# A change to a kernel

A Trainium2 kernel in Tile. Each change is traced through the code before it is run; then its result is given, and at the end why.

## The inputs

From the reference program:

~~~python
D_MODEL = 2048
BATCH = 1
SEQ = 256
DEPTH = 2
N_META = 16
BLOCK = 128
FRONT_PAD = (-N_META) % BLOCK
N_A_LAYERS = DEPTH // 2
N_B_LAYERS = DEPTH - N_A_LAYERS
RWKV_HEAD = 64
RWKV_HEADS = D_MODEL // RWKV_HEAD
LORA_DECAY = 96
LORA_ICLR = 96
LORA_VRES = 64
LORA_GATE = 256
SB_HEAD = 128
SB_HEADS = D_MODEL // SB_HEAD
D_FF = -(-8 * D_MODEL // (3 * 256)) * 256
RMS_EPS = 1e-6
GN_EPS = 64e-5
kernel_name = 'hybrid_rwkv7_stickbreaking_yoco'
_drawn_inputs = setup_inputs
def setup_inputs(seed: int = 0) -> dict:
    key = jax.random.key(seed)
    ks = iter(jax.random.split(key, 48))
    f32 = jnp.float32
    def nrm(shape, scale):
        return jax.random.normal(next(ks), shape, f32) * scale
    def unif(shape, lo, hi):
        return jax.random.uniform(next(ks), shape, f32, lo, hi)
    D, F, NA, NB = D_MODEL, D_FF, N_A_LAYERS, N_B_LAYERS
    d_in = D ** -0.5
    d_out = D ** -0.5 * (2 * DEPTH) ** -0.5
    return {
        'x': nrm((BATCH, SEQ, D), 1.0),
        'meta_tokens': nrm((N_META, D), 1.0),
        'mix_norm_g': 1.0 + nrm((DEPTH, D), 0.02),
        'ffn_norm_g': 1.0 + nrm((DEPTH, D), 0.02),
        'ffn_w_gate': nrm((DEPTH, D, F), d_in),
        'ffn_w_up': nrm((DEPTH, D, F), d_in),
        'ffn_w_down': nrm((DEPTH, F, D), F ** -0.5 * (2 * DEPTH) ** -0.5),
        'rwkv_mu': unif((NA, 6, D), 0.0, 1.0),
        'rwkv_w_r': nrm((NA, D, D), d_in),
        'rwkv_w_k': nrm((NA, D, D), d_in),
        'rwkv_w_v': nrm((NA, D, D), d_in),
        'rwkv_w_o': nrm((NA, D, D), d_out),
        'rwkv_dec_w0': unif((NA, D), -6.0, -1.0),
        'rwkv_dec_w1': nrm((NA, D, LORA_DECAY), d_in),
        'rwkv_dec_w2': nrm((NA, LORA_DECAY, D), 0.1 * LORA_DECAY ** -0.5),
        'rwkv_a_w0': nrm((NA, D), 0.1),
        'rwkv_a_w1': nrm((NA, D, LORA_ICLR), d_in),
        'rwkv_a_w2': nrm((NA, LORA_ICLR, D), 0.1 * LORA_ICLR ** -0.5),
        'rwkv_g_w1': nrm((NA, D, LORA_GATE), d_in),
        'rwkv_g_w2': nrm((NA, LORA_GATE, D), LORA_GATE ** -0.5),
        'rwkv_k_k': 0.85 + nrm((NA, D), 0.02),
        'rwkv_k_a': 1.0 + nrm((NA, D), 0.02),
        'rwkv_r_k': nrm((NA, RWKV_HEADS, RWKV_HEAD), 0.1),
        'rwkv_gn_w': 1.0 + nrm((NA, D), 0.02),
        'rwkv_gn_b': nrm((NA, D), 0.02),
        'rwkv_v_w0': 1.0 + nrm((NA - 1, D), 0.1),
        'rwkv_v_w1': nrm((NA - 1, D, LORA_VRES), d_in),
        'rwkv_v_w2': nrm((NA - 1, LORA_VRES, D), 0.1 * LORA_VRES ** -0.5),
        'kv_norm_g': 1.0 + nrm((D,), 0.02),
        'sb_w_k': nrm((D, D), d_in),
        'sb_w_v': nrm((D, D), d_in),
        'sb_k_gain': 1.0 + nrm((SB_HEAD,), 0.02),
        'sb_w_q': nrm((NB, D, D), d_in),
        'sb_q_gain': 1.0 + nrm((NB, SB_HEAD), 0.02),
        'sb_w_o': nrm((NB, D, D), d_out),
    }
def setup_inputs(seed=0):
    import zlib
    import numpy as np
    out = dict(_drawn_inputs(seed))
    spreads = {}
    factors = {'mix_norm_g': 5.106,
     'ffn_norm_g': 40.744,
     'rwkv_dec_w1': 64.0,
     'rwkv_dec_w2': 64.0,
     'rwkv_a_w0': 4.422,
     'rwkv_a_w1': 4.77,
     'rwkv_a_w2': 4.758,
     'rwkv_k_k': 200.0,
     'rwkv_k_a': 8.0,
     'rwkv_gn_w': 200.0,
     'rwkv_gn_b': 200.0,
     'kv_norm_g': 200.0,
     'sb_k_gain': 200.0,
     'sb_q_gain': 200.0,
     'rwkv_dec_w0': 3.689}
    for name, (base, spread) in spreads.items():
        noise = np.random.default_rng([zlib.crc32(name.encode()), seed]).standard_normal(out[name].shape)
        drawn = base * np.exp(spread * noise) if base else spread * noise
        out[name] = jnp.asarray(drawn.astype(out[name].dtype))
    for name, factor in factors.items():
        out[name] = (out[name] * factor).astype(out[name].dtype)
    return out
~~~

## The kernel

This version passes the check below. Parts that the changes do not touch are left out, as marked.

~~~python
# ... lines 1 to 5 stand in the diff
import concourse.tile as tile
from concourse import mybir
from concourse.bass_utils import run_bass_kernel_spmd
F32 = mybir.dt.float32
F32R = mybir.dt.float32r
AF = mybir.ActivationFunctionType
ALU = mybir.AluOpType
PSUM = bass.MemoryType.PSUM
D = 2048
NK = D // 128
META = 16
SEQ = 256
T = META + SEQ
F = 5632
NQ = 4
FB = F // 128 // NQ
HD = 64
C = 64
NCH = 4
RMS_EPS = 1e-6
GN_EPS = 64e-5
DEC_C = -math.exp(-0.5)
VEC = ["mu0", "mu1", "mu2", "mu3", "mu4", "mu5", "dec_w0", "a_w0", "k_k", "k_a", "r_k",
       "gn_w", "gn_b", "g_mix0", "g_ffn0", "g_kv", "g_mix1", "g_ffn1"]
NV = len(VEC) * NK + 2
CONST = {}
ALIAS = {"kk": "ld", "rs20": "L", "rs21": "Q", "rk": "Q", "Ah": "Tn", "Mp": "Ys", "sq": "ta"}
NRAW = 4
NWHL = 6
G0 = 4
NWX = 10
NSQ = 3
RSTEP = 4
NXL = 7
LEAD = 4
PSTEP = 8
NHEAD = 4
NTAIL = 2
NWARM = 8
KHEAD = 12
ASTRIDE = 2
ASTEP = 4
BUFS = {n: 2 for n in "ARV BK AR0 G An Tt X BV0 Tn Ys Rh S KV0 WV0 y bv hs rn".split()}
BUFS.update(bv=3, pe=6)
def _consts():
    cols = []
    pos = 0
    def put(name, a):
        nonlocal pos
        a = np.asarray(a, np.float32).reshape(128, -1)
        CONST[name] = (pos, a.shape[1])
        cols.append(a)
        pos += a.shape[1]
    p = np.arange(128)
    i64 = np.arange(64)
    blk = (p[:, None] // 64 == p[None, :] // 64).astype(np.float32)
# ... lines 62 to 71 left out
    i16 = np.arange(META)
    m0 = np.zeros((128, 2, META))
    for h in (0, 64):
        for r in (0, 32):
            m0[h + r:h + r + META, 0] = i16[:, None] < i16[None, :]
            m0[h + r:h + r + META, 1] = i16[:, None] <= i16[None, :]
# ... lines 78 to 89 left out
    reset[META::C] = 0
# ... lines 91 to 96 left out
    q = np.arange(SEQ) + META
# ... lines 98 to 112 left out
class Builder:
# ... lines 114 to 119 left out
    def dump(self, name, kt, ap):
        if name in self.dbg:
            n = ap.shape[1]
            self.nc.sync.dma_start(self.dbg[name][kt * 128:kt * 128 + ap.shape[0], :n], ap)
# ... lines 124 to 129 left out
    def vec(self, name, k):
        if name in VEC:
            i = VEC.index(name) * NK + k
            return self.vecs[:, i:i + 1]
        i = self.dvec[name] + k
        return self.dv[:, i:i + 1]
    def weights(self, src, nk, m):
        return [w for part in self.parts(src, nk, m) for w in part]
    def parts(self, src, nk, m):
        nc = self.nc
        step = max(1, 512 // m)
        for j0 in range(0, nk, 2 * step):
# ... lines 142 to 144 left out
            for k0 in range(j0, j1, step):
                k1 = min(j1, k0 + step)
                n = (k1 - k0) * m
# ... lines 148 to 151 left out
                    hi = self.whl.tile([128, n], F32R, name="whi", tag="whi")
                    lo = self.whl.tile([128, n], F32R, name="wlo", tag="wlo")
                part = raw[:, (k0 - j0) * m:(k1 - j0) * m]
                nc.scalar.copy(hi, part)
                nc.vector.tensor_tensor(lo, part, hi.bitcast(F32), ALU.subtract)
                yield [(hi[:, k * m:(k + 1) * m], lo[:, k * m:(k + 1) * m]) for k in range(k1 - k0)]
# ... lines 158 to 174 left out
    def scaled(self, dst, out, rs):
        V, n = self.nc.vector, dst.shape[1]
# ... lines 177 to 181 left out
        V.tensor_tensor(dst, out[:, :n], c, ALU.add)
        V.tensor_tensor(dst, dst, rs, ALU.mult)
    def added(self, h, out):
        n = h.shape[1]
        for c in range(0, out.shape[1], n):
            self.nc.vector.tensor_tensor(h, h, out[:, c:c + n], ALU.add)
# ... lines 188 to 190 left out
        hi = self.whl.tile([128, n], F32R, name="whi", tag="whi")
# ... lines 192 to 236 left out
    def build(self):
        tc, nc = self.tc, self.nc
        with ExitStack() as ctx:
            cp = ctx.enter_context(tc.tile_pool(name="cp", bufs=1))
            self.xs1 = ctx.enter_context(tc.tile_pool(name="xs1", bufs=NK))
            self.whl = ctx.enter_context(tc.tile_pool(name="whl", bufs=NWHL))
# ... lines 243 to 245 left out
            self.rstd_p = ctx.enter_context(tc.tile_pool(name="rstd", bufs=1))
            self.pmm = ctx.enter_context(tc.tile_pool(name="pmm", bufs=2, space=PSUM))
            self.pbank = ctx.enter_context(tc.tile_pool(name="pbank", bufs=1, space=PSUM))
# ... lines 249 to 257 left out
            with ExitStack() as c2:
# ... lines 259 to 261 left out
                self.tp = c2.enter_context(tc.tile_pool(name="tp", bufs=3))
                self.hp = c2.enter_context(tc.tile_pool(name="hp", bufs=NK))
                self.xs2 = c2.enter_context(tc.tile_pool(name="xs2b", bufs=NK))
                self.kr = c2.enter_context(tc.tile_pool(name="kr", bufs=NK))
# ... lines 266 to 275 left out
                self.ffn(1, META)
# ... lines 277 to 285 left out
    def vectors(self):
# ... lines 287 to 294 left out
        nc.vector.memset(self.dv[:, b + 4:b + 5], -math.log(2.0))
        self.lhalf = self.dv[:, b + 4:b + 5]
        self.eps = self.dv[:, b:b + 1]
        self.gneps = self.dv[:, b + 1:b + 2]
# ... lines 299 to 305 left out
        nc.vector.tensor_scalar(self.dv[:, 2 * NK:3 * NK], v16("k_a"), -1.0, 2.0,
                                ALU.mult, ALU.add)
# ... lines 308 to 310 left out
        nc.vector.tensor_scalar(self.dv[:, 3 * NK:9 * NK], self.vecs[:, 0:6 * NK], -1.0, 1.0,
                                ALU.mult, ALU.add)
# ... lines 313 to 318 left out
    def time_mix(self):
        tc, nc, a = self.tc, self.nc, self.a
        hid = self.tc.tile_pool(name="hid", bufs=1)
        self.hid_ctx = ExitStack()
# ... lines 323 to 326 left out
        self.kp = self.hid_ctx.enter_context(tc.tile_pool(name="kp", bufs=NK))
        self.dram = self.hid_ctx.enter_context(
            tc.tile_pool(name="dr", bufs=2, space=bass.MemoryType.DRAM))
        self.l2 = self.hid_ctx.enter_context(
            tc.tile_pool(name="l2", bufs=2, reuse_waits="tile"))
# ... lines 332 to 334 left out
        with ExitStack() as ctx:
            sp = ctx.enter_context(tc.tile_pool(name="sp", bufs=1, reuse_waits="tile"))
# ... lines 337 to 339 left out
            zero = sp.tile([128, 4, 2, 2, 64], F32, name="zero", tag="X", bufs=BUFS["X"])
            zero = zero.rearrange("p a b c t -> p (a b c t)")[:, :325]
            nc.gpsimd.memset(zero, 0.0)
            for i in range(2):
                st = {}
                for n, w in (("B0", 64), ("V0", 64), ("SC0", 128)):
                    st[n] = sp.tile([128, w], F32, name=f"{n}_{i}", tag=f"{n}_{i}")
# ... lines 347 to 352 left out
            self.blk = [sp.tile([128, 128], F32R, name="blk", tag=f"blk{i}") for i in range(2)]
            for t, n in zip(self.blk, ("blk", "blk64")):
                nc.scalar.copy(t, self.cst(n))
            self.P = sp.tile([128, 17 + 65 * NCH], F32, name="P", tag="P")
            nc.gpsimd.memset(self.P[:, 0:1], 1.0)
            nc.gpsimd.memset(self.P[:, 17:].rearrange("p (c t) -> p c t", t=65)[:, :, 0:1], 1.0)
            with tc.manual_schedule(engines={mybir.EngineType.PE, mybir.EngineType.SP}):
                self.scan(sp)
# ... lines 361 to 363 left out
    def prologue(self, hid):
        tc, nc, a = self.tc, self.nc, self.a
        V, A = nc.vector, nc.scalar
        with ExitStack() as ctx:
            x0 = ctx.enter_context(tc.tile_pool(name="x0", bufs=NK))
# ... lines 369 to 381 left out
            for k in range(0, NK, 2):
                sq = x0.tile([128, 2 * T], F32, name="sq", tag="hl")
                A.activation(sq, self.x2[k // 2], AF.Square)
                s2 = xtile()
                V.tensor_tensor(s2, sq[:, :T], sq[:, T:], ALU.add)
# ... lines 387 to 391 left out
            rn = self.rstd_p.tile([128, T], F32, name="rstdt", tag="rstdt")
            A.activation(r, ms, AF.Ln, bias=self.eps)
            A.activation(r, r, AF.Exp, scale=-0.5)
            V.tensor_tensor(rn, r, r, ALU.mult)
            V.scalar_tensor_tensor(rn, ms, RMS_EPS, rn, ALU.add, ALU.mult)
            V.scalar_tensor_tensor(rn, rn, -3.0, r, ALU.add, ALU.mult)
            def mixed(i, k, out):
                u = pt.tile([128, T], F32, name="u", tag="u", bufs=NSQ)
                A.mul(u, hn[k][:, :T], self.vec(f"mu{i}", k))
                V.scalar_tensor_tensor(out, hn[k][:, 1:], self.vec(f"om{i}", k), u, ALU.mult, ALU.add)
# ... lines 402 to 424 left out
            for k in range(NK):
                V.memset(hn[k][:, 0:1], 0.0)
                V.scalar_tensor_tensor(hn[k][:, 1:], xx[k], self.vec("mg0", k), rn, ALU.mult,
# ... lines 428 to 441 left out
            def key_out(m, ps):
                kt = self.kp.tile([128, T], F32, name="kt", tag="kp")
                A.copy(kt, ps)
                self.dump("k", m, kt)
                self.k.append(kt)
                s2 = xtile() if m < NK - 1 else self.rstd_p.tile([128, T], F32, name="s2",
                                                                 tag="rstdt")
                A.activation(s2, kt, AF.Square, scale=self.vec("k_k", m))
# ... lines 450 to 477 left out
            def key_norm(i, t):
                rk = hid.tile([32, T], F32, name="rk", tag="rk")
                t2 = self.rstd_p.tile([128, T], F32, name="kqr", tag="rstdt")[:32]
                A.activation(rk, t, AF.Ln)
                A.activation(rk, rk, AF.Exp, scale=-0.5)
                self.newton(rk, t, 0.0, t2)
                nc.sync.dma_start(self.rkd[16 * i:16 * i + 16], rk[:16])
# ... lines 485 to 497 left out
            def rest():
# ... lines 499 to 533 left out
                for j in range(2):
                    g = xtile()
                    A.activation(g, bk[5, j][:, :T], AF.Tanh, scale=0.5)
                    V.tensor_scalar(g, g, 0.5, 0.5, ALU.mult, ALU.add)
# ... lines 538 to 552 left out
        tick = 0
        p = 0
        while gens or p < NK:
            if p == NK and tail:
                gens.append(tail)
                tail = None
            if p < NK and tick >= p * stride:
                gens.append(make(p))
                p += 1
            for g in list(gens):
                if next(g, 0) == 0:
                    gens.remove(g)
            tick += 1
    def rstd_of(self, ms):
        nc = self.nc
        r = self.rstd_p.tile([128, T], F32, name="rstd", tag="rstd")
        n = ms.shape[1]
        t = self.rstd_p.tile([128, T], F32, name="rstdt", tag="rstdt")
        nc.scalar.activation(r[:, :n], ms, AF.Ln, bias=self.eps)
        nc.scalar.activation(r[:, :n], r[:, :n], AF.Exp, scale=-0.5)
        self.newton(r[:, :n], ms, RMS_EPS, t[:, :n])
        return r[:, :n]
    def newton(self, r, x, eps, t):
        V = self.nc.vector
        V.tensor_tensor(t, r, r, ALU.mult)
        V.scalar_tensor_tensor(t, x, eps, t, ALU.add, ALU.mult)
# ... lines 579 to 585 stand in the diff
        next(stream)
        def fill(k):
            left[0] += k
            while left[0] >= 1:
                left[0] -= 1
                next(stream, 0)
        def two(d):
            return [pairs[p] for p in (2 * d, 2 * d + 1)] if 0 <= d < NK // 2 else []
        def nth(x, i):
            return x[i] if x else None
        self.latest = None
        self.load_low(None, pairs[0])
        for d in range(-2, NK // 2):
            A, B, C, N = two(d), two(d + 1), two(d + 2), two(d + 3)
            f = fill if C else lambda k: fill(k * 7 / 8)
            self.split_low(nth(A, 0), nth(C, 0), self.latest)
            self.load_low(nth(A, 1), nth(C, 1))
            if d == -2:
                C[0].lora(4, 5)
                f(12)
                pop, head_sq, key_max, key_norm = self.late_keys
                head_sq(*pop())
                late = key_max(1)
                f(28)
                self.split_low(None, C[1], self.steps[-1])
                self.load_low(None, N[0])
                C[1].lora(0, 1)
                f(24)
                continue
            for x in A:
                x.states()
            for c in range(1, 5):
                for x in A:
                    x.step(c)
                if not B:
                    fill(1)
                elif c < 3:
                    B[c - 1].neg()
                elif c == 3:
                    if not A:
                        f(6)
                    for x in B:
                        x.chunk0()
            for x in B:
                x.scores()
            if B:
                self.diagonals(B)
            f(6 if A else 2)
            if B:
                B[0].bonus()
            for x in B:
                x.tokens()
            if A:
                A[0].square()
                A[0].variance()
            f(2)
            if B:
                B[1].bonus()
            if A:
                A[1].square()
# ... lines 646 to 670 stand in the diff
                x.left(16)
            f(5)
            if C:
                C[1].lora(0, 1)
            for x in B:
                x.right(16)
            f(5)
            for x in B:
                x.left(32)
            f(5)
            for x in B:
                x.right(32)
            if d == -1:
                key_norm(1, late)
            f(5)
            for x in B:
                x.apply()
            f(5)
            for x in B:
                x.trans()
            f(5)
        fill(100)
    def load_low(self, A, C):
        if not (A or C):
            return
        nc, a = self.nc, self.a
        self.low = self.l2.tile([128, 512], F32, name="w2", tag="w2", bufs=2)
        if C:
            p = C.p
            nc.sync.dma_start(self.low[:, :256], a["lora2"][p][:, :256])
            C.rn = C.t272("rn")
            nc.sync.dma_start(C.rn, self.rkd[2 * p:2 * p + 2].unsqueeze(1).to_broadcast([2, 64, T]))
        if A:
            nc.sync.dma_start(self.low[:, 256:], a["lora2"][A.p][:, 256:512])
    def split_low(self, A, C, after):
        c = slice(0 if C else 256, 512 if A else 256)
        h = self.l2.tile([128, 512], F32R, name="w2h", tag="w2h", bufs=1)
        l = self.l2.tile([128, 512], F32R, name="w2l", tag="w2l", bufs=1)
        hi = self.nc.scalar.copy(h[:, c], self.low[:, c])
        if after:
            nosync = mybir.DependencyInfo(mybir.DependencyClass.NoSync, mybir.DependencyReason.DATA)
            self.tc.add_manual_dep(hi.ins, after.ins.name, nosync,
                                   reason="weights that land late")
        self.nc.vector.tensor_tensor(l[:, c], self.low[:, c], h[:, c].bitcast(F32), ALU.subtract)
        for x, o, r in (C, 0, 96), (A, 256, 128):
            if x:
                x.w2 = [(h[:r, i:i + 128], l[:r, i:i + 128]) for i in (o, o + 128)]
    def bank(self, i, name):
        return self.pbank.tile([128, 512], F32, name=name, tag=f"b{i}")
    def in_step(self, op):
        nosync = mybir.DependencyInfo(mybir.DependencyClass.NoSync, mybir.DependencyReason.DATA)
        self.tc.add_manual_dep(op.ins, self.steps[-1].ins.name, nosync,
                               reason="operands that land late")
    def norms(self, two):
        for x in two:
            x.log()
        for x in two:
            x.norm()
    def diagonals(self, two):
        self.As = self.sp.tile([80, 16, 16], F32, name="As", tag="As")
        for i, x in enumerate(two):
            self.dq[i].dma_start(self.As[i * 40:i * 40 + 40], x.diag(x.s1))
    def solve(self, two):
        V, As = self.nc.vector, self.As
        Ts = self.sp.tile([80, 16, 16], F32, name="Ts", tag="Ts")
        Tm = self.sp.tile([128, 64], F32, name="Tm", tag="KV0", bufs=BUFS["KV0"])[:80]
        self.in_step(V.tensor_tensor(Ts.rearrange("p i t -> p (i t)"), As.rearrange("p i t -> p (i t)"),
                                     self.cst("eye16")[:80], ALU.add))
        for i in range(1, 15):
            n = 15 - i
# ... lines 741 to 748 stand in the diff
        for i, x in enumerate(two):
            x.Tt = x.big("Tt", 5, 64)
            s2 = self.s2[i].rearrange("(a r) i t -> r i a t", r=2)
            for r in range(2):
                self.dq[i].dma_start(x.Tt[HS[r]], s2[r, 0:64])
    def chunks(self, jobs):
        nc = self.nc
        todo = [(src, j, min(j + 8, n)) for src, n in jobs for j in range(0, n, 8)]
        raws = []
        def load():
            if len(raws) < len(todo):
                src, j0, j1 = todo[len(raws)]
                raw = self.wraw.tile([128, (j1 - j0) * 128], F32, name="raw", tag="raw")
                if isinstance(src, list):
                    for i, x in enumerate(src):
                        nc.sync.dma_start(raw[:, i * 128:i * 128 + 128], x)
                else:
                    nc.sync.dma_start(raw, src[:, j0 * 128:j1 * 128])
                raws.append(raw)
        nosync = mybir.DependencyInfo(mybir.DependencyClass.NoSync, mybir.DependencyReason.DATA)
        count = [0]
        self.steps = []
        def split(raw, k0, k1):
            hi, lo = self.whl_pair(raw[:, k0 * 128:k1 * 128])
            count[0] += 1
            if 12 < count[0] <= 30:
                self.tc.add_manual_dep(self.cast.ins, self.steps[4 * (count[0] - 4) + 3].ins.name,
                                       nosync, reason="splits in step with their use")
            return [(hi[:, k * 128:(k + 1) * 128], lo[:, k * 128:(k + 1) * 128])
                    for k in range(k1 - k0)]
# ... lines 779 to 782 left out
        for i, (src, j0, j1) in enumerate(todo):
            for k in range(0, j1 - j0, 4):
# ... lines 785 to 787 left out
                if ahead:
                    yield from ahead
                ahead = w
        yield from ahead
    def stream(self, pairs):
# ... lines 793 to 800 left out
        for p in range(NK):
            for acts, done in (self.xv, pairs[p].after_v), (self.xr, pairs[p].after_r):
                out = self.mmbank()[:, :T]
                for k in range(NK):
                    self.steps.append(self.mm3k(out, next(w), acts[k], k == 0, k == NK - 1))
# ... lines 806 to 809 left out
        steps = [(m, k) for m in range(NHEAD) for k in range(KHEAD)]
        steps += [(m, KHEAD + k) for k in range(2) for m in range(NHEAD)]
        steps += [(m, k) for m in range(NHEAD, NHEAD + NTAIL) for k in range(KHEAD + 2)]
        for m, k in steps:
# ... lines 814 to 818 left out
            self.steps.append(self.mm3k(self.wo[m], next(w), self.o[k], k == 0, False))
            yield 1
    def finish_h(self, k, n0, first, gains):
        nc = self.nc
        h = self.h[k]
        sq = self.tp.tile([128, T], F32, name="sq", tag="tmp")
        nc.scalar.activation(sq[:, n0:], h[:, n0:], AF.Square)
        if first:
            self.sqacc = self.acc.tile([128, T], F32, name="sqacc", tag="sqacc")
            nc.vector.tensor_copy(self.sqacc[:, n0:], sq[:, n0:])
        else:
            nc.vector.tensor_tensor(self.sqacc[:, n0:], self.sqacc[:, n0:], sq[:, n0:], ALU.add)
        return [self.split_gain(h[:, m0:], self.vec(g, k), pool) for g, m0, pool in gains]
# ... lines 832 to 836 left out
    def wo_first(self):
# ... lines 838 to 862 left out
        for m in range(nh + 1, NK):
            self.wo.append(self.proj(a["w_o"][m], self.o, late=m == nh + 1))
            for k in range(len(acts), min(m + 1, len(acts) + 2) if m < NK - 1 else NK):
                h = self.h[k]
                nc.vector.tensor_tensor(h, h, self.wo[k], ALU.add)
# ... lines 868 to 871 left out
    def ffn(self, layer, n0):
        nc, a = self.nc, self.a
        n = T - n0
        gains = [("g_kv", 0, self.xs1), ("g_mix1", META, self.xs2)] if layer == 0 else None
# ... lines 876 to 878 left out
        for q in range(NQ):
            acts = []
            for j in range(FB):
                if q == j == 0:
                    gp, up = self.proj_pair((a[f"w_gate{layer}"][0], a[f"w_up{layer}"][0]), hx)
                else:
                    gp = self.proj(a[f"w_gate{layer}"][q * FB + j], hx)
                t = self.tp.tile([128, T], F32, name="t", tag="tmp")
                self.scaled(t[:, :n], gp, rs)
# ... lines 888 to 909 left out
    def head_norm(self, x, n, gain, out):
        nc = self.nc
        sq = self.at.tile([128, T], F32, name="hsq", tag="hsq")
        nc.scalar.activation(sq[:, :n], x, AF.Square)
        hs = self.at.tile([128, 2 * T], F32R, name="hs", tag="hs")
        nc.scalar.copy(hs[:, :n], sq[:, :n])
        nc.vector.tensor_tensor(hs[:, T:T + n], sq[:, :n], hs[:, :n].bitcast(F32), ALU.subtract)
# ... lines 917 to 920 left out
        with self.tc.issue_after(self.pre.ins):
            nc.scalar.activation(y[:, :n], ms[:, :n], AF.Ln, bias=self.eps)
# ... lines 923 to 925 left out
        nc.vector.scalar_tensor_tensor(t[:, :n], ms[:, :n], RMS_EPS, t[:, :n], ALU.add, ALU.mult)
        nc.vector.tensor_scalar(t[:, :n], t[:, :n], -0.5, 1.5, ALU.mult, ALU.add)
        nc.vector.scalar_tensor_tensor(y[:, :n], y[:, :n], gain, t[:, :n], ALU.mult, ALU.mult)
        nc.vector.tensor_tensor(out, x, y[:, :n], ALU.mult)
    def attention(self):
        tc, nc, a = self.tc, self.nc, self.a
        rs = self.rs
        with ExitStack() as ctx:
            self.pre = tc.keep_in_program_order(
                nc.scalar.preload_act_table_set("natural_log_exp_and_others"))
            self.at = at = ctx.enter_context(tc.tile_pool(name="at", bufs=2))
# ... lines 937 to 940 left out
            def key_norm(m):
                kv = self.kr.tile([128, 2 * T], F32, name="kv", tag="hl")
                k = kv[:, :T]
                Vs.append(kv[:, T:])
# ... lines 945 to 965 left out
            for m in range(NK):
                ps = self.proj(a["sb_w_o"][m], os)
                h = self.h[m]
                self.added(h[:, META:], ps)
                self.dump("h3", m, h[:, META:])
                acts.append(self.finish_h(m, META, m == 0, [("g_ffn1", META, self.xs2)])[0])
            self.hx = acts
            self.rs = self.norm_rstd(META)
    def attn_head(self, m, K, Vv, rs, os):
        nc, a, at = self.nc, self.a, self.at
        PE, V, A = nc.tensor, nc.vector, nc.scalar
        ps = yield from self.proj_steps(a["sb_w_q"][m], self.hx3, ASTEP)
        x = at.tile([128, T], F32, name="qx", tag="kx", bufs=3)
        self.scaled(x[:, :SEQ], ps, rs[:, META:])
# ... lines 980 to 991 left out
        for c0, c1, q0, k0 in parts:
            PE.matmul(z[:, c0:c1], K[:, k0:k0 + 128], q[:, q0:], start=True, stop=True)
# ... lines 994 to 996 left out
        A.activation(e, e, AF.Exp, scale=-1.0)
        A.activation(e, e, AF.Ln, bias=self.one)
        lk = at.tile([128, n], F32, name="lk", tag="lk")
        V.scalar_tensor_tensor(lk, z[:, :n], 0.0, e, ALU.max, ALU.add)
# ... lines 1001 to 1007 left out
        two = lt[:, 112:400].rearrange("p (a t) -> p a t", a=2)[:, :, 128:144]
        PE.matmul(two, ones, lk[:, 400:416].unsqueeze(1).to_broadcast([128, 2, 16]),
                  start=False, stop=True)
        yield 1
        V.tensor_tensor(e, e, lt[:, :n], ALU.add)
# ... lines 1013 to 1024 left out
LORA = lambda nc: nc.gpsimd
HS = (slice(0, 64), slice(64, 128))
ORDER = [(c, (c + i) % 2) for i in (1, 0) for c in range(1, 5)]
class Pair:
    def __init__(self, b, p):
        self.b, self.p, self.nc = b, p, b.nc
        self.V, self.A, self.PE = b.nc.vector, b.nc.scalar, b.nc.tensor
        self.e = p % 2
    def bank(self, name, first, second):
        return self.b.bank(second if self.e else first, name)
    def t272(self, name, n=T):
        tag = ALIAS.get(name, name)
        return self.b.sp.tile([128, n], F32, name=name, tag=tag, bufs=BUFS.get(tag, 1))
    def big(self, name, *shape):
        tag = ALIAS.get(name, name)
        return self.b.sp.tile([128, *shape], F32, name=name, tag=tag, bufs=BUFS.get(tag, 1))
    def vec(self, name):
        return self.b.vec(name, self.p)
    def head_sums(self, name, block, x):
        out = self.bank(name, 4, 5)[:, :T]
# ... lines 1045 to 1047 left out
    def parts(self, x):
        hs = self.b.sp.tile([128, 2 * T], F32R, name="hs", tag="hs", bufs=BUFS["hs"])
# ... lines 1050 to 1052 left out
    def lora(self, bank0, bank1):
        b, p, V, A, nc = self.b, self.p, self.V, self.A, self.nc
        E = LORA(nc)
        kt = b.k[p]
        wd, wa = self.w2
        rn = self.rn
        zw = b.bank(bank0, "zw")
        b.mm3k(zw[:, :T], wd, b.hw, True, True)
        za = b.bank(bank1, "za")
        b.mm3k(za[:, :T], wa, b.ha, True, True)
        L = self.t272("L")
        ld = self.t272("ld")
        A.activation(ld, zw[:, :T], AF.Tanh, bias=self.vec("hdw0"), scale=0.5)
        V.tensor_scalar(ld, ld, 0.5 * DEC_C, 0.5 * DEC_C, ALU.mult, ALU.add)
        V.tensor_tensor_scan(L, b.cst("reset"), ld, 0.0, ALU.mult, ALU.add)
        ta = self.t272("ta")
        A.activation(ta, za[:, :T], AF.Tanh, bias=self.vec("ha0"), scale=0.5)
        self.P = P = b.P
        self.Pc = Pc = P[:, 17:].rearrange("p (c t) -> p c t", t=65)
        A.activation(P[:, 1:17], L[:, :META], AF.Exp)
        A.activation(Pc[:, :, 1:], L[:, META:].rearrange("p (c t) -> p c t", t=C), AF.Exp)
        self.pe = pe = self.big("pe", 4)
        A.activation(pe, L[:, META - 1:META + 3 * C:C], AF.Exp)
        Q = self.t272("Q")
        A.activation(Q, L, AF.Exp, scale=-1.0, bias=b.lhalf)
        self.k2 = k2 = self.t272("k2")
# ... lines 1079 to 1085 stand in the diff
        self.BK = BK = self.big("BK", 4, 2, 64)
        self.AR0 = AR0 = self.big("AR0", 2, META)
        st = b.static[p % 2]
        self.B0, self.V0, self.SC0 = st["B0"], st["V0"], st["SC0"]
        def c4(ap):
            return ap[:, META:].rearrange("p (q r t) -> p q r t", q=2, r=2)
# ... lines 1092 to 1101 stand in the diff
        E.tensor_tensor(par(BK, 1, 0), c4(k2), c4(Q), ALU.mult)
    def after_v(self, vp):
        A = self.A
        A.copy(self.V0[:, 32:32 + META], vp[:, :META])
        A.copy(self.ARV[:, :, 2], vp[:, META:].rearrange("p (c t) -> p c t", t=C))
    def after_r(self, rp):
        V = self.V
        V.tensor_tensor(self.AR0[:, 1], rp[:, :META], self.P[:, 1:17], ALU.mult)
        V.tensor_tensor(self.ARV[:, :, 0], rp[:, META:].rearrange("p (c t) -> p c t", t=C),
                        self.Pc[:, :, 1:], ALU.mult)
        self.rk = self.t272("rk")
        V.scalar_tensor_tensor(self.rk, rp, self.vec("hrk"), self.k2, ALU.mult, ALU.mult)
        self.rk = self.parts(self.rk)
    def chunk0(self):
        PE, cst = self.PE, self.b.cst
        z0 = self.bank("z0", 0, 1)
        for h in HS:
            PE.matmul(z0[h, 0:32], self.B0[h], self.AR0[h].rearrange("p s t -> p (s t)"),
                      start=True, stop=True)
        for h in HS:
            PE.matmul(z0[h, 64:128], self.B0[h], cst("eye64")[h], start=True, stop=True)
        for h in HS:
            PE.matmul(z0[h, 128:192], self.V0[h], cst("cen")[h, h], start=True, stop=True)
        self.V.tensor_tensor(self.SC0.rearrange("p (s x) -> p s x", s=2)[:, :, 0:META],
                             z0[:, 0:32].rearrange("p (s t) -> p s t", s=2),
                             cst("m_c0").rearrange("p (s t) -> p s t", s=2), ALU.mult)
        self.BV0 = self.big("BV0", 128)
        self.A.copy(self.BV0, z0[:, 64:192])
    def scores(self):
        b = self.b
        sb = [self.bank("ba", 2, 0), self.bank("bb", 3, 1)]
        for c, h in ORDER:
            q, r = (c - 1) // 2, (c - 1) % 2
            u = (r * 2 + q) * 128
            self.PE.matmul(sb[h][:, u:u + 128], self.BK[HS[h], c - 1].rearrange("p s t -> p (s t)"),
                           self.ARV[HS[h], c - 1, 0:2].rearrange("p s t -> p (s t)"),
# ... lines 1138 to 1149 left out
        self.nc.gpsimd.tensor_copy(self.Rh, self.ARV[:, :, 0])
# ... lines 1151 to 1154 left out
    def neg(self):
        b = self.b
        b0 = [self.bank("b00", 0, 2), self.bank("b01", 1, 3)]
        for c, h in ORDER:
            q, r = (c - 1) // 2, (c - 1) % 2
            self.PE.matmul(b0[h][HS[r], q * 64:(q + 1) * 64], self.ARV[HS[h], c - 1, 1],
# ... lines 1161 to 1164 left out
    def bonus(self):
        bp = self.head_sums("bonus", self.b.blk[0], self.rk)
        self.bv = self.t272("bv")
        self.V.tensor_tensor(self.bv[:, :META], self.V0[:, 32:32 + META], bp[:, :META], ALU.mult)
        c4 = lambda x: x[:, META:].rearrange("p (c t) -> p c t", t=C)
        self.V.tensor_tensor(c4(self.bv), self.ARV[:, :, 2], c4(bp), ALU.mult)
    def tokens(self):
        b, PE, A = self.b, self.PE, self.A
        tb = self.bank("tb", 2, 0)
        for r in range(2):
            for q in range(2):
                u = (r * 2 + q) * 128
                PE.transpose(tb[:, u:u + 128], self.BK[:, q * 2 + r].rearrange("p s t -> p (s t)"),
                             b.cst("ident"))
        tv = self.bank("tv", 3, 1)
        for r in range(2):
            for q in range(2):
                u = (r * 2 + q) * 128
                c = q * 2 + r
                PE.matmul(tv[HS[r], u:u + 128], self.ARV[:, c, 1], b.cst("ident"), start=True, stop=True)
                PE.matmul(tv[HS[1 - r], u:u + 128], self.ARV[:, c, 2], b.cst("cen"), start=True, stop=True)
        for r in range(2):
            A.copy(self.G[:, r, :, 0].rearrange("p (h q) t -> p h q t", h=2),
                   tb[:, r * 256:r * 256 + 256].rearrange("p (q h t) -> p h q t", q=2, h=2))
        self.X = X = self.big("X", 4, 2, 2, 64)
# ... lines 1190 to 1197 stand in the diff
                PE.matmul(kv[HS[r], (h * 2 + q) * 64:(h * 2 + q + 1) * 64],
                          self.G[HS[1 - r], r, h * 2 + q, 2], X[HS[1 - r], r * 2 + q, 0, h],
                          start=True, stop=True)
        for h in HS:
            PE.matmul(k0[h, 0:64], self.SC0[h, 0:64], self.BV0[h, 64:128], start=True, stop=True)
        for r in range(2):
            A.copy(X[HS[r], r * 2:r * 2 + 2, 1],
                   kv[HS[r], 0:256].rearrange("p (h q t) -> p q h t", q=2, h=2))
        self.KV0 = self.big("KV0", 64)
        A.copy(self.KV0, k0[:, 0:64])
    def left(self, s):
        b, V, PE = self.b, self.V, self.PE
        Tt, An = self.Tt, self.An
        flat = "p c t -> p (c t)"
        self.Tn = self.big("Tn", 4, 64)
        op = V.transpose(self.Tn.rearrange(flat), Tt[:, :4].rearrange(flat))
        if s == 16:
            b.in_step(op)
        yb = self.bank("yb", 2, 3)
        for i in range(4):
            for r in HS:
                PE.matmul(yb[r, i * 64:i * 64 + 64], An[r, i], Tt[r, i], start=True, stop=True)
        if s == 32:
            for h in HS:
                PE.matmul(yb[h, 256:320], Tt[h, 4], self.KV0[h], start=True, stop=True)
        self.Ys = self.big("Ys", 4, 64)
        V.tensor_tensor(self.Ys, yb[:, :256].rearrange("p (c t) -> p c t", t=64),
                        b.cst(f"lv{s}").unsqueeze(1).to_broadcast([128, 4, 64]), ALU.mult)
        if s == 32:
            self.WV0 = self.big("WV0", 64)
            V.tensor_tensor(self.WV0, yb[:, 256:320], self.BV0[:, 64:128], ALU.add)
    def right(self, s):
        zb = self.bank("zb", 4, 5)
        for i in range(4):
            for r in HS:
                self.PE.matmul(zb[r, i * 64:i * 64 + 64], self.Tn[r, i], self.Ys[r, i], start=True, stop=True)
# ... lines 1234 to 1236 left out
        self.V.tensor_tensor(self.Tt[:, :4], self.Tt[:, :4],
                             zb[:, :256].rearrange("p (c t) -> p c t", t=64), ALU.add)
# ... lines 1239 to 1241 left out
    def apply(self):
        b, X = self.b, self.X
        wa = self.bank("wa", 2, 3)
# ... lines 1245 to 1251 left out
        self.Ah = self.big("Ah", 4, 64)
        self.V.tensor_copy(self.Ah, wa.rearrange("p (a s t) -> p a s t", a=4, s=2)[:, :, 0])
        for r in range(2):
            b.latest = self.A.copy(X[HS[r], r * 2:r * 2 + 2, 0], wa4[HS[r], :, :, 1])
    def trans(self):
        b, V = self.b, self.V
        self.Mp = self.big("Mp", 4, 64)
        rm = [self.bank("rm0", 4, 2), self.bank("rm1", 5, 3)]
        for c, h in [(1, 0), (2, 1), (3, 0), (4, 1), (1, 1), (2, 0), (3, 1), (4, 0)]:
            q, r = (c - 1) // 2, (c - 1) % 2
            self.PE.matmul(rm[r][HS[h], q * 128:q * 128 + 128], self.Ah[HS[r], h * 2 + q],
                           self.G[HS[r], r, h * 2 + q, 0:2], start=True, stop=True)
        for r in range(2):
            x = rm[r][:, :256].rearrange("p (q s t) -> p q s t", q=2, s=2)
            V.tensor_tensor(self.Mp.rearrange("p (q r) t -> p q r t", q=2)[:, :, r], x[:, :, 0],
                            b.cst("eye64").unsqueeze(1).to_broadcast([128, 2, 64]), ALU.add)
            rh = self.Rh.rearrange("p (q r) t -> p q r t", q=2)[:, :, r]
            V.tensor_tensor(rh, x[:, :, 1], rh, ALU.add)
    def half(self, kind, c, i):
        o = META + (c - 1) * C if kind == "y" else T + (c - 1) * 64
        return self.cb[HS[i], o:o + 64]
    def states(self):
        PE = self.PE
        self.cb = cb = self.bank("cb", 4, 5)
        for h in HS:
            PE.matmul(cb[h, 0:META], self.WV0[h], self.SC0[h, 64:64 + META], start=True, stop=True)
        for c in range(1, 5):
            q, r = (c - 1) // 2, (c - 1) % 2
            for kind in "sy" if c < 4 else "y":
                for i in range(2):
                    x, g = self.X[:, r * 2 + q, 0, i], self.G[:, r, i * 2 + q]
                    w = (g[:, 0], x) if kind == "s" else (x, g[:, 1])
                    PE.matmul(self.half(kind, c, i), *w, start=False, stop=False, skip_group_check=True)
    def step(self, c):
        A, S = self.A, self.S
        for kind in "sy" if c < 4 else "y":
            for i, h in enumerate(HS):
                w = (self.Mp[h, c - 1], S[h, c - 1]) if kind == "s" else (S[h, c - 1], self.Rh[h, c - 1])
                self.PE.matmul(self.half(kind, c, i), *w, start=False, stop=True, skip_group_check=True)
        if c < 4:
            A.activation(S[:, c], self.cb[:, T + (c - 1) * 64:T + c * 64], AF.Copy,
                         scale=self.pe[:, c:c + 1])
            return
        self.y = self.t272("y")
        A.copy(self.y, self.cb[:, :T])
        self.b.dump("y", self.p, self.y)
    def square(self):
        sq = self.t272("sq")
        self.A.activation(sq, self.y, AF.Square)
        self.squares = self.parts(sq)
    def variance(self):
        self.vb = self.head_sums("vb", self.b.blk[1], self.squares)
    def log(self):
        self.rs2 = self.t272(f"rs2{self.e}")
        self.A.activation(self.rs2, self.vb, AF.Ln, bias=self.b.gneps)
    def norm(self):
        V, A, y, vb, rs2 = self.V, self.A, self.y, self.vb, self.rs2
        A.activation(rs2, rs2, AF.Exp, scale=-0.5)
        sq = self.t272("sq")
        V.tensor_tensor(sq, rs2, rs2, ALU.mult)
        V.scalar_tensor_tensor(sq, vb, GN_EPS, sq, ALU.add, ALU.mult)
        V.scalar_tensor_tensor(rs2, sq, -3.0, rs2, ALU.add, ALU.mult)
        V.tensor_tensor(y, y, rs2, ALU.mult)
        V.scalar_tensor_tensor(y, y, self.vec("mgn"), self.bv, ALU.mult, ALU.add)
# ... lines 1316 to 1322 stand in the diff
        self.V.scalar_tensor_tensor(o, self.y, self.vec("gn_b"), gp[:, :T], ALU.add, ALU.mult)
        b.dump("o", self.p, o)
        b.oraw.append(o)
def blocks(w, m=128):
    k, n = w.shape
    return np.ascontiguousarray(w.reshape(k // 128, 128, n // m, m).transpose(2, 1, 0, 3)
                                ).reshape(n // m, 128, (k // 128) * m)
def prepare(i):
    f = lambda n: np.asarray(i[n], np.float32)
    xt = np.concatenate([f("meta_tokens"), f("x")[0]], 0).T
    out = {"xT": np.ascontiguousarray(xt.reshape(NK, 128, T).transpose(1, 0, 2))}
    out["consts"] = CONST_ARR
    mu = f("rwkv_mu")[0]
    vs = {f"mu{j}": mu[j] for j in range(6)}
    vs.update(dec_w0=f("rwkv_dec_w0")[0], a_w0=f("rwkv_a_w0")[0], k_k=f("rwkv_k_k")[0],
              k_a=f("rwkv_k_a")[0], r_k=f("rwkv_r_k")[0].reshape(-1), gn_w=f("rwkv_gn_w")[0],
              gn_b=f("rwkv_gn_b")[0], g_mix0=f("mix_norm_g")[0], g_ffn0=f("ffn_norm_g")[0],
              g_kv=f("kv_norm_g"), g_mix1=f("mix_norm_g")[1], g_ffn1=f("ffn_norm_g")[1])
    cols = [vs[n].reshape(NK, 128).T for n in VEC]
    cols += [f("sb_k_gain").reshape(128, 1), f("sb_q_gain")[0].reshape(128, 1)]
    out["vecs"] = np.ascontiguousarray(np.concatenate(cols, 1))
    for n, s in (("w_r", "rwkv_w_r"), ("w_k", "rwkv_w_k"), ("w_v", "rwkv_w_v"), ("w_o", "rwkv_w_o"),
                 ("sb_w_q", "sb_w_q"), ("sb_w_o", "sb_w_o")):
        out[n] = blocks(f(s)[0])
    for n in ("sb_w_k", "sb_w_v"):
        out[n] = blocks(f(n))
# ... lines 1349 to 1372 left out
~~~

## The check

Each version is built for the chip and then run in the instruction-level simulator with its race detector on. The run must end, and the outputs must be finite and agree with the reference within bounds. A version can fail by a data race, a semaphore race, a deadlock, NaN or inf, wrong values, a read of memory that it has not written, or a refusal by the build. The simulator fills memory that was never written with NaN and refuses most reads of bytes that still belong to an earlier tile. Tile gives a tile its slot at its first write; tiles of one tag take their slots in the order in which the code first writes them, while other ready work may be reordered; a deadlock over slots is found when the kernel is built.

## Change 1, to the kernel above

~~~diff
--- before.py
+++ after.py
@@ -1,5 +1,5 @@
 import math
-from contextlib import ExitStack
+from contextlib import ExitStack, nullcontext
 import numpy as np
 import concourse.bacc as bacc
 import concourse.bass as bass
@@ -579,7 +579,7 @@
         V.tensor_scalar(t, t, -0.5, 1.5, ALU.mult, ALU.add)
         V.tensor_tensor(r, r, t, ALU.mult)
     def scan(self, sp):
-        self.sp = sp
+        self.sp, tc = sp, self.tc
         pairs = {p: Pair(self, p) for p in range(NK)}
         stream = self.stream(pairs)
         left = [0]
@@ -646,25 +646,26 @@
             f(2)
             if A:
                 A[1].variance()
-                self.norms(A)
-            if C:
-                C[0].lora(2, 3)
             f(2)
-            if B:
-                self.solve(B)
-            f(4)
-            if A:
-                A[0].gate()
-            if A or C:
-                self.split_low(nth(A, 1), nth(C, 1), self.steps[-1])
-                self.load_low(nth(B, 0), nth(N, 0))
-            f(2)
-            for x in B:
-                x.values()
-            f(6)
-            if A:
-                A[1].gate()
-            f(10 if A else 8)
+            with tc.issue_after(self.solve(B).ins) if B else nullcontext():
+                if A:
+                    self.norms(A)
+                if C:
+                    C[0].lora(2, 3)
+                f(4)
+                if A or C:
+                    self.split_low(nth(A, 1), nth(C, 1), self.steps[-1])
+                    self.load_low(nth(B, 0), nth(N, 0))
+                f(4)
+                for x in B:
+                    x.values()
+                f(4)
+                if A:
+                    A[0].gate()
+                f(4)
+                if A:
+                    A[1].gate()
+                f(6 if A else 4)
             if B:
                 self.inverse(B)
             for x in B:
@@ -741,8 +742,9 @@
             t = Tm[:, :i * n].rearrange("p (i t) -> p i t", t=n)
             V.tensor_tensor(t, Ts[:, 0:i, i:i + 1].to_broadcast([80, i, n]),
                             As[:, i:i + 1, i + 1:].to_broadcast([80, i, n]), ALU.mult)
-            V.tensor_tensor(Ts[:, 0:i, i + 1:], Ts[:, 0:i, i + 1:], t, ALU.add)
+            op = V.tensor_tensor(Ts[:, 0:i, i + 1:], Ts[:, 0:i, i + 1:], t, ALU.add)
         self.Ts = Ts
+        return op
     def inverse(self, two):
         for i, x in enumerate(two):
             self.dq[i].dma_start(x.diag(self.s2[i]), self.Ts[i * 40:i * 40 + 40])
@@ -1079,7 +1081,8 @@
         E.tensor_scalar(k2, ta, self.vec("k_a"), self.vec("oka"), ALU.mult, ALU.add)
         E.tensor_tensor(k2, k2, kt, ALU.mult)
         kk = self.t272("kk")
-        V.scalar_tensor_tensor(kk, kt, self.vec("k_k"), rn, ALU.mult, ALU.mult)
+        E.tensor_scalar(kk, kt, self.vec("k_k"), -1.0, ALU.mult, ALU.mult)
+        E.tensor_tensor(kk, kk, rn, ALU.mult)
         b.dump("kk", p, kk)
         b.dump("k2", p, k2)
         self.ARV = ARV = self.big("ARV", 4, 3, 64)
@@ -1092,10 +1095,11 @@
         def par(tile, first, second):
             f = tile.rearrange("p (q r) s t -> p q (r s) t", q=2)
             return f[:, :, first:second + 3:2 + second - first]
-        V.scalar_tensor_tensor(AR0[:, 0], kk[:, :META], -1.0, P[:, :META], ALU.mult, ALU.mult)
-        V.scalar_tensor_tensor(ARV[:, :, 1], kk[:, META:].rearrange("p (c t) -> p c t", t=C), -1.0,
-                               Pc[:, :, :C], ALU.mult, ALU.mult)
-        V.scalar_tensor_tensor(kk, ta, 1.0, kk, ALU.add, ALU.mult)
+        E.tensor_tensor(AR0[:, 0], kk[:, :META], P[:, :META], ALU.mult)
+        E.tensor_tensor(ARV[:, :, 1], kk[:, META:].rearrange("p (c t) -> p c t", t=C), Pc[:, :, :C],
+                        ALU.mult)
+        E.tensor_scalar(ta, ta, -1.0, -1.0, ALU.mult, ALU.add)
+        E.tensor_tensor(kk, ta, kk, ALU.mult)
         E.tensor_tensor(self.B0[:, 0:META], kk[:, :META], Q[:, :META], ALU.mult)
         E.tensor_tensor(par(BK, 0, 1), c4(kk), c4(Q), ALU.mult)
         E.tensor_tensor(self.B0[:, 32:32 + META], k2[:, :META], Q[:, :META], ALU.mult)
@@ -1190,8 +1194,8 @@
         A.copy(X[:, :, 0], tv.rearrange("p (c h t) -> p c h t", c=4, h=2))
     def values(self):
         b, PE, A, X = self.b, self.PE, self.A, self.X
-        kv = self.bank("kv", 2, 4)
-        k0 = self.bank("k0", 3, 5)
+        kv = self.bank("kv", 2, 0)
+        k0 = self.bank("k0", 3, 1)
         for h in range(2):
             for c in range(1, 5):
                 q, r = (c - 1) // 2, (c - 1) % 2
@@ -1316,7 +1320,7 @@
     def gate(self):
         b = self.b
         w = self.w2
-        gp = self.bank("gp", *((0, 1) if self.p < NK - 2 else (4, 5)))
+        gp = self.bank("gp", 4, 5)
         b.mm3k(gp[:, :T], w[0], b.hg[0], True, False)
         b.mm3k(gp[:, :T], w[1], b.hg[1], False, True)
         o = b.kp.tile([128, T], F32, name="o", tag="kp")
~~~

### Trace

1. The hunks, in order.
 - Import: adds `nullcontext`.
 - `scan` head: a local `tc`.
 - `scan` middle: `solve(B)` moves ahead of `norms(A)` and `C[0].lora(2, 3)`. Norms, lora, split/load, values and both gates now sit inside `tc.issue_after(self.solve(B).ins)`. The fills are redistributed.
 - `solve`: returns its last VectorE op.
 - `lora`: `kk` moves to GpSimd with a negated sign, and `AR0[:,0]`, `ARV[:,:,1]` and the `kk` update move there too. `ta` is rewritten in place.
 - `values`: odd pairs use banks 0 and 1 instead of 4 and 5.
 - `gate`: always banks 4/5.

2. Fill counts. Before, from the moved region: 2+4+2+6+10 = 24 with A, 22 without. After, counting the unchanged `f(2)`: 2+4+4+4+4+6 = 24 with A, and 22 without. The stream position at the end of the region is the same.

3. Signs in `lora`. Now kk = -(kt·k_k)·rn, so `AR0[:,0]` = kk·P equals the former -1·kk·P. Next, ta' = -ta-1, and ta'·kk = (ta+1)·kt·k_k·rn, the same as before. Does anything need the old `ta` after the rewrite? `k2` reads `ta` in the earlier line `E.tensor_scalar(k2, ta, ...)`, and the printed later lines use only `kk`, `k2` and `Q`. The values agree.

4. Legality of the GpSimd operands. `kk`, `kt`, `rn`, `P`, `ARV`, `AR0` and `ta` come from `sp` or `kp`, both SBUF pools; none is in PSUM, which the Trainium skill forbids to GpSimd. `kk` reuses tag `ld`, whose `ld` tile is last read by the scan before `kk` is written. This closes on the `tensor_tensor_scan` line.

5. Banks of `values`. Within B the even pair takes 2 and 3, the odd pair 0 and 1. `C[0].lora(2, 3)` precedes it; zw and za are read by the two Tanh activations. `ta` has one slot, shared with `sq`, so that Tanh follows the norms' `sq` tiles. All of these precede `values` in the text, so bank order alone raises no cycle. The later `C[1].lora(0, 1)` follows the copies that drain kv and k0.

6. Banks of `gate`. `vb` of A occupies 4 for the even pair, 5 for the odd pair. `norm` reads `vb` before `gate` writes its `gp`, and `gp` is read by `gate`'s last vector op before `zb` reuses 4/5. The tag order is consistent.

7. The new edge. `issue_after` puts each VectorE instruction of the block behind the last op of `solve(B)`. Can something that `solve` needs depend on a VectorE op in the block? `solve` begins with `self.in_step(V.tensor_tensor(Ts...))`, and `in_step` puts that op after `self.steps[-1]`, the newest stream matmul on PE. PE runs under `manual_schedule`, in written order. So `solve` stands behind PE work written before it, and each such PE instruction must be able to go without the norms.

8. PE work written before `solve` at d = 0: A = pairs 0,1; B = pairs 2,3; C = pairs 4,5. The order is `B[0].bonus()`, tokens, `A[0].square()`, `A[0].variance()`, `f(2)`, `B[1].bonus()`, `A[1].square()`, `f(2)`, `A[1].variance()`, `f(2)`, `solve(B)`. Since C is nonempty, the last `f(2)` advances the stream by two, and `stream` appends a step per `mm3k`. Thus `steps[-1]` is a PE instruction after `A[1].variance()`.

9. What does `A[1].variance()` wait for? `head_sums` uses `self.bank(name, 4, 5)`. Pair 1 is odd, so `vb` goes to b5. `B[1].bonus()` is for pair 3, also odd, so its `bp` went to b5 just before. `pbank` has one buffer per tag, so `vb` of pair 1 cannot be written until both VectorE multiplies of pair 3's bonus have read `bp`. Those multiplies write `self.bv`.

10. The slots of `bv`. `BUFS.update(bv=3, pe=6)` gives three. At d = -1, B was pairs 0,1, and their bonuses took slots 0 and 1. At d = 0, `B[0].bonus()` for pair 2 takes slot 2. Pair 3's `bv` is the fourth tile and needs pair 0's `bv` released. Its only printed reader after the bonus is the last line of `norm`: `V.scalar_tensor_tensor(y, y, self.vec("mgn"), self.bv, ...)`. No diff line changes that count of three.

11. How did the earlier version satisfy this? There `norms(A)` had no edge to `solve`. VectorE and ScalarE are outside `manual_schedule`, so pair 0's log and norm, whose `vb` is in b4 and already written, may be scheduled ahead of pair 3's `bv`. `log` of pair 1 need not come first, because pair 0 uses `rs20` and pair 1 `rs21`, under different tags. The `sq` tiles ahead of it in tag `ta` are the two squares, which need only `y` and their splits. So pair 0's norm releases the slot, then pair 3's bonus runs, then pair 1's variance.

12. With the change, pair 0's norm is inside the `with`, and the chain is:
 - pair 0's norm on VectorE is behind `solve(B)`'s last op;
 - `solve(B)`'s first op is behind `steps[-1]`;
 - that step is on PE behind pair 1's variance matmul;
 - that matmul waits for b5, held by pair 3's `bp`;
 - `bp` is freed by pair 3's `bv` writes;
 - those wait for pair 0's `bv`, freed only by pair 0's norm.
 The chain closes on itself. Is a free slot possible? Pairs 0, 1 and 2 hold all three, and pair 1's `bv` is likewise read only in its own norm, which is in the same block.

13. Remaining places: lines 1045 to 1047 of `head_sums` and 806 to 809 of `stream` are left out. The printed bank line and step append carry the chain without them. `nullcontext` covers empty B, where no edge is made, so the tail trips are unaffected.

14. Weighing: arithmetic, fills, banks of `values` and `gate`, and GpSimd operands hold up. The cycle of step 12 does not depend on timing, since every link is a program order, a slot or an explicit edge. It first occurs at d = 0, the first trip with both A and B. The forecast is a deadlock over slots, found when the kernel is built and scheduled.

Verdict before the run: it deadlocks (chance of passing: 6 in 100).

### Result

The version deadlocked.

~~~text
DeadlockException: Deadlock detected!
Tile bv_3473 (needed by I-3474, InstTensorTensor from kernel.py::1172) is waiting for a slot of tag 'bv' (without tag= or offset=, a tile's tag is its name) of pool 'sp' (bufs=3); all of that tag's slots are held by bv_2582, bv_2636, bv_3417.
Tile rn_3613 (needed by I-3614, InstDMACopy from kernel.py::703) is waiting for a slot of tag 'rn' (without tag= or offset=, a tile's tag is its name) of pool 'sp' (bufs=2); all of that tag's slots are held by rn_2751, rn_3221.
Tile vb_3493 (needed by I-3494, InstMatmult from kernel.py::1048) is waiting for a slot of tag 'b5' of pool 'pbank' (bufs=1); all of that tag's slots are held by bonus_3470.
Tile whi_3719 (needed by I-3721, InstTensorCopy from kernel.py::193) is waiting for a slot of tag 'whi' (without tag= or offset=, a tile's tag is its name) of pool 'whl' (bufs=6); all of that tag's slots are held by whi_3404, whi_3481, whi_3589, whi_3617, whi_3667, whi_3692.
If the tiles on a line above must be live at the same time, raise bufs= for their tag or give some of them another tag.
  line 1373, in kernel: with tile.TileContext(nc) as tc:
~~~

## Trying a fix

Step 12 found it: bv_3473 is pair 3's `bv`, its three slots held by pairs 0, 1 and 2; vb_3493 waits on b5 behind bonus_3470. `solve(B)` must take its `steps[-1]` before `A[1].variance()`; a fourth `bv` slot would cost SBUF space.

~~~diff
--- before.py
+++ after.py
@@ -645,8 +645,9 @@
                 A[1].square()
             f(2)
+            solved = self.solve(B) if B else None
             if A:
                 A[1].variance()
             f(2)
-            with tc.issue_after(self.solve(B).ins) if B else nullcontext():
+            with tc.issue_after(solved.ins) if B else nullcontext():
                 if A:
                     self.norms(A)
~~~

`solve` now hangs on a step written after pair 3's bonus matmul but before pair 1's variance, so it can finish, pair 0's norm can free `bv`, and b5 follows. No count, space total or fill changes, and the norms stay behind `solve`. The risk is a second cycle through tag `ta`, `hs` or the GpSimd part of `lora`, or one through left-out stream lines; the printed orders show none. Chance of passing: 77 in 100.

The patched version passed the check.

The run confirms that `solve(B)`, placed ahead of `A[1].variance()`, builds and meets the bounds; the patched version was not run on a chip. It cures the fault and keeps every part of the change. It gives up part of the delay that `in_step` gave: with A and C both present, `solve` is tied to a stream step two earlier, so operands that land late have less cover. A fourth `bv` slot, in the printed line `BUFS.update(bv=3, pe=6)`, is another place where the chain could be broken, at a cost in SBUF space; it was not tried.

## Why change 1 failed

The rule comes from the code and the message: with three `bv` slots and one `b5` buffer, work put behind an op must not be what frees the slots that this op waits for. Before the change, `self.norms(A)` had no edge to `solve`, so the even pair's norm could free its `bv` whatever `solve` waited for. The patch keeps the norms behind `solve` and takes `solve` from behind the `vb` that needs `b5`.

On a chip. The build stops while the instructions are being ordered, so no program exists and nothing reaches a chip.

The trace in hindsight. The forecast was right. Step 12 decided it, and the result settles its doubt about a free slot: there was none. The patched version breaks the chain at its third link, that `self.steps[-1]` stands on PE behind pair 1's variance matmul.

Step 5 weighs bank order alone and never tests the edge on the norms; step 12 supplies it. Step 6 holds for what it tests, `vb`, `gp` and `zb` on banks 4 and 5: the patched version leaves `gate` on those banks and passes. The order of `bonus` and `vb` on `b5`, which the change left alone, is given by step 9.

Step 2 recounts to 24 and 22. Steps 8 and 9 rest partly on omitted lines, as step 13 says. What step 13 says of the tail holds for the new edge only: in the tail B is empty at d = 7 alone, and there the norms still move behind an `f(2)`.

To carry over. When a block of work is put behind an instruction with `issue_after`, check whether anything that instruction waits for, directly or through other work (here program-ordered PE work and a single-buffer bank), needs a tile slot that only the block's own ops release.
